# A change to a kernel

A Trainium2 kernel in Tile for eight cores. Each change is traced through the code before it is run; then its result is given, and at the end why.

## The inputs

From the reference program:

~~~python
D_MODEL = 1024
BATCH = 1
SEQ = 256
DEPTH = 2
D_RNN = D_MODEL
N_LRU_BLOCKS = 8
LRU_BLOCK = D_RNN // N_LRU_BLOCKS
CONV_WIDTH = 4
CONV_PAD_LEFT = 1
LRU_C = 8.0
HEAD_DIM = 64
HEADS_PER_GROUP = 4
WINDOWS = (128, 512, 2048)
DILATIONS = (1, 4, 16)
N_GROUPS = len(WINDOWS)
N_ATT_HEADS = N_GROUPS * HEADS_PER_GROUP
ATT_WIDTH = N_ATT_HEADS * HEAD_DIM
ATT_OUT = HEADS_PER_GROUP * HEAD_DIM
ROT_DIM = HEAD_DIM // 4
ROPE_THETA = 500000.0
BAND_BLOCK = 64
N_BRANCHES = 2
IN_WIDTH = 2 * D_RNN + 3 * ATT_WIDTH + N_BRANCHES * D_MODEL
D_FF = 2816
N_EXPERTS = 8
TOP_K = 2
D_EXPERT = 3584
N_DENSE = (DEPTH + 1) // 2
N_MOE = DEPTH // 2
RMS_EPS = 1e-6
kernel_name = "hybrid_rglru_dilated_attn_moe_encoder"
_drawn_inputs = setup_float32
def setup_float32(seed: int = 0) -> dict:
    key = jax.random.key(0)
    ks = jax.random.split(key, 24)
    f32 = jnp.float32
    def nrm(k, shape, fan_in):
        return jax.random.normal(k, shape, f32) * (fan_in ** -0.5)
    u = jax.random.uniform(ks[10], (DEPTH, 2, D_RNN), f32, 0.9, 0.999)
    a0 = u ** (1.0 / LRU_C)
    lru_lambda = jnp.log(a0) - jnp.log1p(-a0)
    return {
        "x": jax.random.normal(ks[0], (BATCH, SEQ, D_MODEL), f32),
        "norm_mix_g": 1.0 + 0.02 * jax.random.normal(ks[1], (DEPTH, D_MODEL), f32),
        "w_in": nrm(ks[2], (DEPTH, D_MODEL, IN_WIDTH), D_MODEL),
        "conv_w": nrm(ks[3], (DEPTH, CONV_WIDTH, D_RNN), CONV_WIDTH),
        "conv_b": 0.02 * jax.random.normal(ks[4], (DEPTH, D_RNN), f32),
        "w_rgate": nrm(ks[5], (DEPTH, 2, N_LRU_BLOCKS, LRU_BLOCK, LRU_BLOCK), LRU_BLOCK),
        "b_rgate": 0.02 * jax.random.normal(ks[6], (DEPTH, 2, D_RNN), f32),
        "w_igate": nrm(ks[7], (DEPTH, 2, N_LRU_BLOCKS, LRU_BLOCK, LRU_BLOCK), LRU_BLOCK),
        "b_igate": 0.02 * jax.random.normal(ks[8], (DEPTH, 2, D_RNN), f32),
        "lru_lambda": lru_lambda,
        "w_proj_lru": nrm(ks[11], (DEPTH, D_RNN, D_MODEL), D_RNN),
        "w_proj_att": nrm(ks[12], (DEPTH, ATT_OUT, D_MODEL), ATT_OUT),
        "w_out": nrm(ks[13], (DEPTH, D_MODEL, D_MODEL), D_MODEL),
        "norm_ffn_g": 1.0 + 0.02 * jax.random.normal(ks[14], (DEPTH, D_MODEL), f32),
        "w_dense_gate": nrm(ks[15], (N_DENSE, D_MODEL, D_FF), D_MODEL),
        "w_dense_up": nrm(ks[16], (N_DENSE, D_MODEL, D_FF), D_MODEL),
        "w_dense_down": nrm(ks[17], (N_DENSE, D_FF, D_MODEL), D_FF),
        "w_router": nrm(ks[18], (N_MOE, D_MODEL, N_EXPERTS), D_MODEL),
        "w_exp_gate": nrm(ks[19], (N_MOE, N_EXPERTS, D_MODEL, D_EXPERT), D_MODEL),
        "w_exp_up": nrm(ks[20], (N_MOE, N_EXPERTS, D_MODEL, D_EXPERT), D_MODEL),
        "w_exp_down": nrm(ks[21], (N_MOE, N_EXPERTS, D_EXPERT, D_MODEL), D_EXPERT),
        "final_norm_g": 1.0 + 0.02 * jax.random.normal(ks[22], (D_MODEL,), f32),
    }
def setup_float32(seed=0):
    import zlib
    import numpy as np
    out = dict(_drawn_inputs(seed))
    spreads = {}
    factors = {'b_rgate': 3.326, 'b_igate': 2.945, 'final_norm_g': 2.824}
    for name, (base, spread) in spreads.items():
        noise = np.random.default_rng([zlib.crc32(name.encode()), seed]).standard_normal(out[name].shape)
        drawn = base * np.exp(spread * noise) if base else spread * noise
        out[name] = __import__('jax').numpy.asarray(drawn.astype(out[name].dtype))
    for name, factor in factors.items():
        out[name] = (out[name] * factor).astype(out[name].dtype)
    return out
def setup_inputs():
    return {k: jnp.asarray(v).astype(jnp.bfloat16) for k, v in setup_float32(0).items()}
~~~

## The kernel

This version passes the check below. Parts that the changes do not touch are left out, as marked.

~~~python
import numpy as np
from concourse import mybir
import concourse.bass as bass
BF = mybir.dt.bfloat16
F32 = mybir.dt.float32
I32 = mybir.dt.int32
U32 = mybir.dt.uint32
ACTF = mybir.ActivationFunctionType
ALU = mybir.AluOpType
AX = mybir.AxisListType
G8 = [list(range(8))]
ALL = ("core_a", "core_b", "hbm")
EPS = 1e-6
DEPTH = 4
def input_shard_spec():
    return {
        "conv_w": (None, None, ALL),
        "conv_b": (None, ALL),
        "w_rgate": (None, None, ALL, None, None),
        "b_rgate": (None, None, ALL),
        "w_igate": (None, None, ALL, None, None),
        "b_igate": (None, None, ALL),
# ... lines 23 to 35 left out
    }
def _tables():
    pos = np.arange(256, dtype=np.float32)
    inv = (np.float32(500000.0) ** (-np.arange(0, 16, 2, dtype=np.float32) / np.float32(16))).astype(np.float32)
# ... lines 40 to 56 left out
        for tp in range(2):
# ... lines 58 to 62 left out
class Arena:
    def __init__(self, pool, start, size):
        self.pool, self.at, self.end = pool, start, start + size
    def tile(self, shape, dt, name):
        n = int(np.prod(shape[1:])) * (2 if dt == BF else 4)
        n = (n + 31) // 32 * 32
        t = self.pool.tile(list(shape), dt, name=name, offset=self.at)
        self.at += n
        assert self.at <= self.end, (name, self.at, self.end)
        return t
def kernel(tc, ins, outs):
# ... lines 74 to 91 left out
    ):
        KB = 1024
        mm = nc.tensor.matmul
# ... lines 95 to 101 left out
        def load(dst, src):
            i = nc.sync.dma_start(out=dst, in_=src)
            if len(loads) >= DEPTH:
                tc.add_manual_dep(
                    i.ins,
                    loads[-DEPTH].ins.name,
                    mybir.DependencyInfo(mybir.DependencyClass.Sync, mybir.DependencyReason.DATA),
                    reason="bounded queue",
                )
            loads.append(i)
            return i
        ident = C.tile([128, 128], BF, name="ident")
        identf = C.tile([128, 128], F32, name="identf")
        tri = C.tile([128, 128], BF, name="tri")
        iota = C.tile([128, 256], BF, name="iota")
        ones = C.tile([128, 128], BF, name="ones")
        core = C.tile([128, 98], F32, name="core")
        NROW = 25
        prow = C.tile([NROW, 128], BF, name="prow")
        par = C.tile([128, NROW], F32, name="par")
        pay = C.tile([128, 146], F32, name="pay")
        xnG = C.tile([128, 8, 146], F32, name="xnG")
        R0 = Arena(M, 56 * KB, 56 * KB)
        RD = Arena(M, 112 * KB, 56 * KB)
        RX = Arena(M, 168 * KB, 27 * KB)
        def wset(a, l):
            return dict(
                xy=a.tile([128, 8, 2, 128], BF, f"wxy{l}"),
                gg=a.tile([128, 8, 2, 128], BF, f"wgg{l}"),
                q=a.tile([128, 8, 256], BF, f"wq{l}"),
                q0=a.tile([128, 8, 64], BF, f"wq0{l}"),
                gate=a.tile([128, 4, 128], BF, f"wgate{l}"),
                pl=a.tile([128, 8, 128], BF, f"wpl{l}"),
                pa=a.tile([64, 4, 128], BF, f"wpa{l}"),
                o=a.tile([128, 8, 128], BF, f"wo{l}"),
            )
        W0 = wset(R0, 0)
        fg = R0.tile([128, 8, 352], BF, "fg")
        fu = R0.tile([128, 8, 352], BF, "fu")
        fd = R0.tile([128, 3, 1024], BF, "fd")
        def rset(a1, a2, l):
            return dict(
                rx=a1.tile([128, 2, 8, 64], BF, f"rx{l}"),
                att=a1.tile([64, 8, 128], BF, f"attG{l}"),
                xg=a1.tile([128, 8, 256], BF, f"xgG{l}"),
                st=a1.tile([128, 8, 2], F32, f"stG{l}"),
                lru=a2.tile([128, 8, 256], BF, f"lruG{l}"),
                m=a2.tile([128, 8, 256], BF, f"mG{l}"),
            )
        GR0 = rset(R0, R0, 0)
        xT = [R0.tile([128, 256], F32, "xT0")] + [C.tile([128, 256], F32, name=f"xT{i}") for i in range(1, 4)]
        W1 = wset(RX, 1)
        GR1 = rset(RD, RX, 1)
        frx = RD.tile([128, 8, 256], BF, "frx")
        mask = RD.tile([128, 3, 256], BF, "mask")
        convd = RD.tile([128, 8, 128], BF, "convd")
        actbase = RD.at
        x = ins["x"][0]
        xn = [M.tile([128, 1024], BF, name=f"xn{t}", offset=t * 2 * KB) for t in range(2)]
        xo = M.tile([128, 2, 128], BF, name="xo", offset=4 * KB)
        xs = [M.tile([128, 1024], BF, name=f"xs{t}", offset=(5 + 2 * t) * KB) for t in range(2)]
        prow0 = C.tile([8, 128], BF, name="prow0")
        nc.sync.dma_start(out=ident[:], in_=d_id[:, :])
        for t in range(2):
            load(xn[t][:], x[t * 128 : (t + 1) * 128, :])
        nc.scalar.dma_start(out=prow0[:], in_=ins["norm_mix_g"][0].rearrange("(k p) -> k p", p=128))
        wr = C.tile([128, 8], BF, name="wr")
        gfb = C.tile([128, 128], BF, name="gfb")
        def small_loads():
            sd = nc.sync.dma_start
            sd(out=mask[:].rearrange("p a b -> p (a b)"), in_=d_mask[bass.ds(spid % 2, 1), :, :].rearrange("o p f -> (o p) f"))
            sd(out=xo[:], in_=x[:, bass.ds(spid * 128, 128)].rearrange("(t p) c -> p t c", p=128))
            sd(out=wr[:], in_=ins["w_router"][0])
            sd(out=gfb[:], in_=ins["final_norm_g"].rearrange("(o c) -> o c", o=1).to_broadcast([128, 128]))
            sd(out=identf[:], in_=d_idf[:, :])
            sd(out=tri[:], in_=d_tri[:, :])
            sd(out=iota[:], in_=d_iota[:, :])
        def load_w(W, l):
            w = ins["w_in"][l].rearrange("(k p) f -> p k f", p=128)
            H = (slice(0, 4), slice(4, 8))
# ... lines 182 to 219 left out
        ed = ins["w_exp_down"][0, 0].rearrange("(k p) f -> p k f", p=128)
        def load_gu(src, dst):
            for qt in range(4):
                for k in range(8):
                    c = slice(qt * 896, qt * 896 + 896)
                    load(dst[:, k, c], src[:, k, c])
        with order:
            mhalf = C.tile([128, 2], F32, name="mhalf")
            nc.vector.memset(mhalf[:], -0.5)
            warm = C.tile([128, 1], F32, name="warm")
            two = C.tile([128, 1], F32, name="two")
            nc.vector.memset(two[:], 2.0)
            nc.scalar.preload_act_table_set("natural_log_exp_and_others")
            def rsqrt(o, i):
                nc.vector.tensor_scalar(o, i, 1024 * EPS, None, ALU.add)
                nc.gpsimd.tensor_tensor(o, o, mhalf[:, 0 : o.shape[-1]], ALU.pow)
            nc.vector.memset(ones[:], 1.0)
            def keep_warm(n):
                ps = PA.tile([128, 512], F32, name="pa")
                for _ in range(n):
                    mm(ps[:], lhsT=ones[:], rhs=ones[:].unsqueeze(1).to_broadcast([128, 4, 128]), start=True, stop=True)
            keep_warm(4)
            A = Arena(M, actbase, 168 * KB - actbase)
            hT = A.tile([128, 8, 256], BF, "hT")
            act_after_hn = A.at
            rr = C.tile([128, 8], F32, name="rr")
            pp0 = PST.tile([128, 1024], BF, name="tp")
            nc.tensor.transpose(pp0[:, 0:8], prow0[:], ident[0:8, 0:8])
            gm0 = C.tile([128, 8], F32, name="gm0")
# ... lines 249 to 252 left out
            for t in range(2):
                pt = PA.tile([128, 512], F32, name="pa")[:].bitcast(BF)
# ... lines 255 to 266 left out
            rsqrt(rr[:, 2:4], rr[:, 0:2])
            def conv_diag(l):
                for j in range(4 * l, 4 * l + 4):
                    nc.vector.tensor_scalar(convd[:, j, :], ident[:], par[:, j : j + 1], None, ALU.mult)
            g32 = C.tile([128, 3], F32, name="g32")
            hb = C.tile([128, 8], F32, name="hb")
            sp = C.tile([128, 3, 4], F32, name="sp")
            sp4 = C.tile([128, 4], F32, name="sp4")
            gfin = C.tile([128, 128], F32, name="gfin")
            def params():
                pp = PST.tile([128, 1024], BF, name="tp")
# ... lines 278 to 289 left out
            def late_params():
                nc.vector.tensor_scalar(g32[:], par[:, 22:25], 32.0, None, ALU.mult)
                nc.vector.tensor_scalar(gfin[:], gfb[:], 32.0, None, ALU.mult)
                conv_diag(1)
                po = PST.tile([128, 1024], BF, name="tp")
                for t in range(2):
                    nc.tensor.transpose(po[:, t * 128 : (t + 1) * 128], xo[:, t, :], ident[:])
                nc.scalar.copy(xT[0][:], po[:, 0:256])
            wg = M.tile([128, 8, 3584], BF, name="wg", offset=0)
            load_gu(eg, wg)
            def rows_to_cols_a(rst, A):
                dg = A.tile([128, 2, 2, 128], BF, "dg")
                for t in range(2):
                    nc.vector.tensor_scalar(dg[:, 0, t, :], ident[:], rst[:, t : t + 1], None, ALU.mult)
                for t in range(2):
                    nc.vector.scalar_tensor_tensor(dg[:, 1, t, :], ident[:], rst[:, t : t + 1], dg[:, 0, t, :], ALU.mult, ALU.subtract)
                return dg
            def rows_to_cols_b(dg, A):
                rb = A.tile([128, 256], F32, "rb")
                pr2 = PA.tile([128, 512], F32, name="pa")
                for i in range(2):
                    mm(pr2[:, 0:256], lhsT=ones[:], rhs=dg[:, i, :, :].rearrange("p t f -> p (t f)"), start=i == 0, stop=i == 1)
                nc.scalar.copy(rb[:], pr2[:, 0:256])
                return rb
            def finish_stats(R, A):
                rs = A.tile([128, 4], F32, "rs")
                nc.vector.tensor_reduce(rs[:, 0:2], R["st"][:].rearrange("p r s -> p s r"), axis=AX.X, op=ALU.add)
                rsqrt(rs[:, 2:4], rs[:, 0:2])
                return rs[:, 2:4]
            def mixer(l, W, R, cc, sems, hT, xin, xout, gnext):
                A = Arena(M, act_after_hn, 168 * KB - act_after_hn)
                rst = rr[:, 2:4] if l == 0 else finish_stats(R, A)
                rx = R["rx"]
                snd = A.tile([128, 4, 2, 2, 64], BF, "snd")
                pqs = []
                for t in range(2):
                    pq = PA.tile([128, 512], F32, name="pa")
# ... lines 327 to 330 left out
                for t in range(2):
# ... lines 332 to 335 left out
                    m1 = A.tile([128, 4, 16], F32, f"m1{t}")
                    m2 = A.tile([128, 4, 2, 8], F32, f"m2{t}")
# ... lines 338 to 348 left out
                )
                cc.wait_inc(sems[0], 16, acquire=[rx[:]])
                px = PA.tile([128, 512], F32, name="pa")
                for k in range(8):
                    mm(px[:, 0:256], lhsT=W["xy"][:, k, 0, :], rhs=hT[:, k, :], start=k == 0, stop=k == 7)
                rb = rows_to_cols_b(rows_to_cols_a(rst, A), A)
                p0 = PA.tile([128, 512], F32, name="pa")
                for k in range(8):
                    mm(p0[:, 0:64], lhsT=hT[:, k, bass.ds((tpid % 2) * 128, 128)], rhs=W["q0"][:, k, :], start=k == 0, stop=k == 7)
                ro = A.tile([128, 2], F32, "ro")
# ... lines 359 to 361 left out
                xp = A.tile([128, 264], BF, "xp")
# ... lines 363 to 367 left out
                q0 = A.tile([128, 64], BF, "q0")
                q0s = A.tile([128, 64], F32, "q0s")
                nc.scalar.activation(out=q0s[:], in_=p0[:, 0:64], func=ACTF.Copy, scale=ro[:, 1:2])
                r1 = A.tile([128, 16], F32, "r1")
                r2 = A.tile([128, 2, 8], F32, "r2")
# ... lines 373 to 377 left out
                py = PA.tile([128, 512], F32, name="pa")
                def y_part(ks):
                    for k in ks:
                        mm(py[:, 0:256], lhsT=W["xy"][:, k, 1, :], rhs=hT[:, k, :], start=k == 0, stop=k == 7)
                pc = PA.tile([128, 512], F32, name="pa")
# ... lines 383 to 385 left out
                xc = A.tile([128, 256], BF, "xc")
                xcf = A.tile([128, 256], F32, "xcf")
                nc.scalar.activation(out=xc[:], in_=pc[:, 0:256], func=ACTF.Identity, bias=par[:, 8 + l : 9 + l])
                nc.vector.tensor_scalar(xcf[:], pc[:, 0:256], par[:, 8 + l : 9 + l], None, ALU.add)
                pg = PSS.tile([128, 1536], F32, name="ps")
# ... lines 391 to 394 left out
                tg = A.tile([128, 4, 256], F32, "tgate")
# ... lines 396 to 400 left out
                ge = A.tile([128, 4, 256], F32, "ge")
                nc.vector.tensor_tensor(ge[:, 3, :], py[:, 0:256], rb[:], ALU.mult)
                la = A.tile([128, 2, 256], F32, "la")
# ... lines 404 to 407 left out
                av = A.tile([128, 2, 256], F32, "av")
                th = A.tile([128, 2, 256], F32, "th")
                e2 = A.tile([128, 2, 256], F32, "e2")
# ... lines 411 to 414 left out
                pt = PST.tile([128, 1024], BF, name="tp")
                qk = A.tile([128, 6, 128], BF, "qk")
# ... lines 417 to 425 left out
                S = PSS.tile([128, 1536], F32, name="ps")
# ... lines 427 to 432 left out
                ix = A.tile([128, 2, 256], F32, "ix")
# ... lines 434 to 440 left out
                sm = A.tile([128, 4], F32, "sm")
                nc.vector.tensor_reduce(sm[:, 0:1], Sv, axis=AX.XY, op=ALU.max, negate=True)
                nc.vector.scalar_tensor_tensor(ge[:, 2, :], ge[:, 1, :], 1.0, ge[:, 3, :], ALU.add, ALU.mult)
                P = A.tile([128, 3, 256], BF, "P")
# ... lines 445 to 448 left out
                pgg = PA.tile([128, 512], F32, name="pa")
# ... lines 450 to 453 left out
                dgs = A.tile([128, 128], BF, "dgs")
                nc.vector.tensor_scalar(dgs[:], ident[:], sm[:, 2:3], None, ALU.mult)
                nc.vector.tensor_tensor(ix[:], ix[:], tp1[:], ALU.mult)
                hh = A.tile([128, 2, 256], F32, "hh")
                nc.vector.tensor_tensor_scan(hh[:, 0, :], av[:, 0, :], ix[:, 0, :], 0.0, ALU.mult, ALU.add)
                keep_warm(4)
                pt2 = PSS.tile([128, 1536], F32, name="ps")
                for i in range(6):
                    mm(pt2[:, i * 128 : (i + 1) * 128], lhsT=P[:, i // 2, (i % 2) * 128 : (i % 2 + 1) * 128], rhs=dgs[:], start=True, stop=True)
                PT = A.tile([128, 6, 128], BF, "PT")
# ... lines 464 to 466 left out
                pat = PA.tile([128, 512], F32, name="pa")
                for i in range(6):
                    mm(pat[0:64, 0:128], lhsT=rx[:, i % 2, 5 + i // 2, :], rhs=PT[:, i, :], start=i == 0, stop=i == 5)
                attb = A.tile([64, 128], BF, "attb")
# ... lines 471 to 473 left out
                lru = A.tile([128, 256], BF, "lru")
                nc.vector.scalar_tensor_tensor(lru[:], hh[:, 0, :], 0.5, ge[:, 2, :], ALU.mult, ALU.mult)
                cc.remote_dma_broadcast_einops(R["lru"][:], lru[:], remote_sem=sems[1], repeat="R p f -> S p R f")
                cc.remote_dma_broadcast_einops(R["att"][:], attb[:], remote_sem=sems[2], repeat="R p f -> S p R f")
                cc.wait_inc(sems[2], 16, acquire=[R["att"][:]])
                cc.wait_inc(sems[1], 16, acquire=[R["lru"][:]])
                if l == 0:
                    late_params()
                keep_warm(10)
                B = Arena(M, tg_at, 8 * KB)
                tb = B.tile([128, 2, 256], F32, "tb")
# ... lines 485 to 488 left out
                xg0 = B.tile([128, 256], F32, "xg0")
                nc.gpsimd.tensor_scalar(xg0[:], xin[:], g32[:, gnext : gnext + 1], None, ALU.mult)
                gh = B.tile([128, 1], F32, "gh")
                nc.gpsimd.tensor_scalar(gh[:], g32[:, gnext : gnext + 1], 0.5, None, ALU.mult)
                pb = PA.tile([128, 512], F32, name="pa")
                for h in range(4):
                    mm(pb[:, 256:512], lhsT=W["pa"][:, h, :], rhs=R["att"][:, 2 * h : 2 * h + 2, :].rearrange("p a b -> p (a b)"), start=h == 0, stop=h == 3)
                pb2 = PA.tile([128, 512], F32, name="pa")
                for k in range(8):
                    mm(pb2[:, 0:256], lhsT=W["pl"][:, k, :], rhs=R["lru"][:, k, :], start=k == 0, stop=k == 7)
                mg = B.tile([128, 2, 256], F32, "mg")
                nc.vector.scalar_tensor_tensor(mg[:, 1, :], tb[:, 1, :], 1.0, pb[:, 256:512], ALU.add, ALU.mult)
                nc.vector.scalar_tensor_tensor(mg[:, 0, :], tb[:, 0, :], 1.0, pb2[:, 0:256], ALU.add, ALU.mult)
                mb = B.tile([128, 256], BF, "mb")
                nc.vector.tensor_tensor(mb[:], mg[:, 0, :], mg[:, 1, :], ALU.add)
                cc.remote_dma_broadcast_einops(R["m"][:], mb[:], remote_sem=sems[3], repeat="R p f -> S p R f")
                cc.wait_inc(sems[3], 16, acquire=[R["m"][:]])
                keep_warm(10)
                pw = PA.tile([128, 512], F32, name="pa")
                for k in range(8):
                    mm(pw[:, 0:256], lhsT=W["o"][:, k, :], rhs=R["m"][:, k, :], start=k == 0, stop=k == 7)
                xg = B.tile([128, 256], BF, "xg")
                nc.vector.scalar_tensor_tensor(xg[:], pw[:, 0:256], gh[:, 0:1], xg0[:], ALU.mult, ALU.add)
                nc.vector.scalar_tensor_tensor(xout[:], pw[:, 0:256], 0.5, xin[:], ALU.mult, ALU.add)
                return xg
            def gather(xg, xsl, R, cc, sa, sb):
                A = Arena(M, act_after_hn, 168 * KB - act_after_hn)
                cc.remote_dma_broadcast_einops(R["xg"][:], xg[:], remote_sem=sa, repeat="R p f -> S p R f")
                sq = A.tile([128, 256], BF, "sq")
                nc.scalar.activation(out=sq[:], in_=xsl[:], func=ACTF.Square)
                pr = PA.tile([128, 512], F32, name="pa")
                for t in range(2):
                    mm(pr[:, t : t + 1], lhsT=sq[:, t * 128 : (t + 1) * 128], rhs=ones[:, 0:1], start=True, stop=True)
                st = A.tile([128, 2], F32, "st")
                nc.scalar.copy(st[:], pr[:, 0:2])
                cc.remote_dma_broadcast_einops(R["st"][:], st[:], remote_sem=sb, repeat="R p f -> S p R f")
                keep_warm(9)
                cc.wait_inc(sa, 16, acquire=[R["xg"][:]])
                cc.wait_inc(sb, 16, acquire=[R["st"][:]])
            shared = [GR0[k][:] for k in GR0] + [GR1[k][:] for k in GR1] + [frx[:], xnG[:]]
            with tc.collective(replica_groups=G8, shared_outs=shared, sems=14) as cc:
                sm = cc.sems
                xg = mixer(0, W0, GR0, cc, sm[0:4], hT, xT[0], xT[1], 0)
                gather(xg, xT[1], GR0, cc, sm[4], sm[5])
                A = Arena(M, act_after_hn + 4 * KB, 164 * KB - act_after_hn)
                hN = GR0["xg"]
                fh = A.tile([128, 3, 256], BF, "fh")
                pfs = []
                rb = None
                for m in range(3):
                    n = 128 if m < 2 else 96
                    pf = PA.tile([128, 512], F32, name="pa")
# ... lines 541 to 545 left out
                    zz = A.tile([128, 256], F32, f"fz{m}")
                    tt = A.tile([128, 256], F32, f"ft{m}")
# ... lines 548 to 551 left out
                xg0 = A.tile([128, 256], F32, "fxg0")
                nc.gpsimd.tensor_scalar(xg0[:], xT[1][:], g32[:, 2:3], None, ALU.mult)
                gh = A.tile([128, 1], F32, "fgh")
                nc.gpsimd.tensor_scalar(gh[:], g32[:, 2:3], 0.5, None, ALU.mult)
                fs = A.tile([128, 8, 256], BF, "fsnd")
                for j in range(0, 8, 2):
                    pd = PA.tile([128, 512], F32, name="pa")
                    for jj in range(2):
                        for m in range(3):
                            n = 128 if m < 2 else 96
                            mm(pd[:, jj * 256 : (jj + 1) * 256], lhsT=fd[0:n, m, (j + jj) * 128 : (j + jj + 1) * 128], rhs=fh[0:n, m, :], start=m == 0, stop=m == 2)
                    dst = fs[:, j : j + 2, :].rearrange("p a b -> p (a b)")
                    if j % 4 == 0:
                        nc.scalar.copy(dst, pd[:])
                    else:
                        nc.vector.tensor_copy(dst, pd[:])
                cc.remote_dma_broadcast_einops(frx[:], fs[:], remote_sem=sm[6], rearrange="R p S f -> S p R f")
                cc.wait_inc(sm[6], 16, acquire=[frx[:]])
                keep_warm(10)
                pd = PA.tile([128, 512], F32, name="pa")
                for k in range(8):
                    mm(pd[:, 0:256], lhsT=ident[:], rhs=frx[:, k, :], start=k == 0, stop=k == 7)
                fy = A.tile([128, 256], F32, "fy")
                nc.vector.tensor_tensor(fy[:], pd[:, 0:256], rb[:], ALU.mult)
                xg = A.tile([128, 256], BF, "fxg")
                nc.vector.scalar_tensor_tensor(xg[:], fy[:], gh[:, 0:1], xg0[:], ALU.mult, ALU.add)
                nc.vector.scalar_tensor_tensor(xT[2][:], fy[:], 0.5, xT[1][:], ALU.mult, ALU.add)
                wu = M.tile([128, 8, 3584], BF, name="wu", offset=56 * KB)
                load_gu(eu, wu)
                gather(xg, xT[2], GR1, cc, sm[7], sm[8])
                xg = mixer(1, W1, GR1, cc, sm[9:13], GR1["xg"], xT[2], xT[3], 1)
                A = Arena(M, act_after_hn, 168 * KB - act_after_hn)
                A = Arena(M, act_after_hn, 168 * KB - act_after_hn)
                xlo = A.tile([128, 256], BF, "xlo")
                xf3 = A.tile([128, 256], F32, "xf3")
                nc.vector.tensor_scalar(xf3[:], xT[3][:], g32[:, 1:2], None, ALU.mult)
                nc.vector.tensor_tensor(xlo[:], xf3[:], xg[:], ALU.subtract)
                sq = A.tile([128, 256], BF, "sq2")
                nc.scalar.activation(out=sq[:], in_=xT[3][:], func=ACTF.Square)
                pt = PST.tile([128, 1024], BF, name="tp")
                pl = PA.tile([128, 512], F32, name="pa")
                for t in range(2):
                    ts = slice(t * 128, (t + 1) * 128)
                    nc.tensor.transpose(pt[:, ts], xg[:, ts], ident[:])
                for t in range(2):
                    ts = slice(t * 128, (t + 1) * 128)
                    mm(pl[:, t * 9 : t * 9 + 8], lhsT=xg[:, ts], rhs=wr[:], start=True, stop=False)
                    mm(pl[:, t * 9 : t * 9 + 8], lhsT=xlo[:, ts], rhs=wr[:], start=False, stop=True)
                    mm(pl[:, t * 9 + 8 : t * 9 + 9], lhsT=sq[:, ts], rhs=ones[:, 0:1], start=True, stop=True)
                nc.scalar.copy(pay[:, 0:128].bitcast(BF), pt[:, 0:256])
                nc.vector.tensor_copy(pay[:, 128:146], pl[:, 0:18])
                cc.remote_dma_broadcast_einops(xnG[:], pay[:], remote_sem=sm[13], repeat="R p f -> S p R f")
                cc.wait_inc(sm[13], 16, acquire=[xnG[:]])
            wd = M.tile([128, 28, 1024], BF, name="wd", offset=112 * KB)
            for k in range(0, 28, 2):
                load(wd[:, k : k + 2, :], ed[:, k : k + 2, :])
            L = Arena(M, 168 * KB, 27 * KB)
            heT = L.tile([128, 28, 256], BF, "heT")
            XeT = L.tile([128, 8, 256], BF, "XeT")
            x3n = L.tile([128, 2, 128], F32, "x3n")
            Sc = L.tile([128, 2, 256], BF, "Sc")
            tE = [L.tile([128, 256], F32, f"tE{i}") for i in range(2)]
            yT = L.tile([128, 8, 256], BF, "yT")
# ... lines 615 to 618 left out
            oh = L2.tile([128, 2, 256], BF, "oh")
            ohw = L.tile([128, 2, 256], BF, "ohw")
            pes = [PA.tile([128, 2, 256], F32, name="pa") for i in range(4)]
# ... lines 622 to 626 left out
            rt = C.tile([128, 64], F32, name="rt")
            ssum = C.tile([128, 2, 9], F32, name="ssum")
            v8 = C.tile([128, 2, 8], F32, name="v8")
            i8 = C.tile([128, 2, 8], U32, name="i8")
# ... lines 631 to 640 left out
            eqv = eq.rearrange("p (t i) -> p t i", t=2)
            nc.vector.tensor_scalar(eqv, i8[:, :, 0:2], core[:, 96:97], None, ALU.is_equal)
            sel = C.tile([128, 2], BF, name="sel")
            nc.vector.tensor_tensor(sel[:], eqv[:, :, 0], eqv[:, :, 1], ALU.add)
            ppc = PSS.tile([128, 1536], F32, name="ps")
            ppos = ppc[:, 0:512]
            pcnt = ppc[:, 512:1024]
            mm(ppos[:, 0:2], lhsT=tri[:], rhs=sel[:], start=True, stop=False, skip_group_check=True)
            mm(ppos[:, 1:2], lhsT=ones[:], rhs=sel[:, 0:1], start=False, stop=True, skip_group_check=True)
            mm(pcnt[0:1, 0:1], lhsT=ones[:, 0:1], rhs=sel[:, 0:1], start=True, stop=False)
            mm(pcnt[0:1, 0:1], lhsT=ones[:, 0:1], rhs=sel[:, 1:2], start=False, stop=True)
            cnt = C.tile([1, 1], I32, name="cnt")
            nc.vector.tensor_scalar(cnt[:], pcnt[0:1, 0:1], 1.0, None, ALU.max)
            nc.vector.tensor_tensor(rt[:, 12:14], v8[:, :, 1], v8[:, :, 0], ALU.subtract)
            nc.vector.tensor_tensor(rt[:, 12:14], rt[:, 12:14], rstd, ALU.mult)
            nc.scalar.activation(out=rt[:, 14:16], in_=rt[:, 12:14], func=ACTF.Exp)
            nc.scalar.preload_act_table_set("silu_and_others")
            nc.vector.tensor_scalar(rt[:, 8:10], sel[:], -512.0, 512.0, ALU.mult, ALU.add)
            nc.vector.tensor_tensor(rt[:, 10:12], rt[:, 8:10], ppos[:, 0:2], ALU.add)
            for t in range(2):
                nc.vector.tensor_scalar(oh[:, t, :], iota[:], rt[:, 10 + t : 11 + t], rt[:, t : t + 1], ALU.is_equal, ALU.mult)
            sh = {}
            for nm, eng in (("pe", nc.tensor), ("act", nc.scalar), ("dve", nc.vector)):
                n = eng.value_load(cnt[0:1, 0:1], min_val=1, max_val=256)
                r1 = eng.shape_register(0)
                eng.move_shape([r1], [[(1, n)]])
                sh[nm] = r1
                if nm == "act" or nm == "dve":
                    r2 = eng.shape_register(1)
                    eng.move_shape([r2], [[(1, n), (256, 2)]])
                    sh[nm + "2"] = r2
            def dyn(ap, r):
                return ap.shape_from_register(sh[r])
            for j in range(4):
# ... lines 675 to 697 left out
            pt = PST.tile([128, 1024], BF, name="tp")
# ... lines 699 to 704 left out
            pn = PSS.tile([128, 1536], F32, name="ps")
            for t in range(2):
                nc.tensor.transpose(pn[:, t * 128 : (t + 1) * 128], xT[3][:, t * 128 : (t + 1) * 128], identf[:])
            nc.vector.tensor_copy(x3n[:].rearrange("p a b -> p (a b)"), pn[:, 0:256])
            TL = Arena(M, 0, 56 * KB)
            yn = TL.tile([128, 2, 1024], BF, "yn")
            for kb in range(4):
                for c in range(8):
# ... lines 713 to 722 left out
                    if kb == 3 and c % 2:
                        j = c // 2
                        if j % 2:
                            nc.scalar.activation(out=dyn(yT[:, 2 * j : 2 * j + 2, :], "act2"), in_=dyn(pe[:], "act2"), func=ACTF.Copy)
                        else:
                            nc.vector.tensor_copy(dyn(yT[:, 2 * j : 2 * j + 2, :], "dve2"), dyn(pe[:], "dve2"))
            ptt = PSS.tile([128, 1536], F32, name="ps")[:].bitcast(BF)
            for j in range(4):
                pt = ptt[:, j * 512 : (j + 1) * 512]
                for hf in range(2):
                    for jj in range(2):
                        c = 2 * j + jj
                        nc.tensor.transpose(pt[:, hf * 256 + jj * 128 : hf * 256 + (jj + 1) * 128], yT[:, c, hf * 128 : (hf + 1) * 128], ident[:])
                if j % 2:
                    nc.scalar.copy(yn[:, :, j * 256 : (j + 1) * 256], pt.rearrange("p (h f) -> p h f", h=2))
                else:
                    nc.vector.tensor_copy(yn[:, :, j * 256 : (j + 1) * 256], pt.rearrange("p (h f) -> p h f", h=2))
            osnd = [TL.tile([128, 8, 128], BF, f"osnd{t}") for t in range(2)]
            orx = [TL.tile([128, 8, 128], BF, f"orx{t}") for t in range(2)]
            fpay = [TL.tile([128, 66], F32, f"fpay{t}") for t in range(2)]
            fG = [TL.tile([128, 8, 66], F32, f"fG{t}") for t in range(2)]
            fin = [TL.tile([128, 1024], BF, f"fin{t}") for t in range(2)]
            x4 = [TL.tile([128, 128], F32, f"x4{t}") for t in range(2)]
            scr = [TL.tile([128, 128], F32, f"scr{t}") for t in range(2)]
            fs2 = [TL.tile([128, 4], F32, f"fs2{t}") for t in range(2)]
            with tc.collective(replica_groups=G8, shared_outs=[o[:] for o in orx + fG], sems=4) as cc:
                sm = cc.sems
                for t in range(2):
                    for q in range(2):
                        ps = PA.tile([128, 512], F32, name="pa")
                        for h in range(2):
                            r = slice(q * 512 + h * 256, q * 512 + h * 256 + 256)
                            for hf in range(2):
                                mm(ps[:, h * 256 : (h + 1) * 256], lhsT=Sc[:, hf, t * 128 : (t + 1) * 128], rhs=yn[:, hf, r], start=hf == 0, stop=hf == 1)
                        dst = osnd[t][:, q * 4 : q * 4 + 4, :].rearrange("p a b -> p (a b)")
                        if q == 0:
                            nc.scalar.copy(dst, ps[:])
                        else:
                            nc.vector.tensor_copy(dst, ps[:])
                    cc.remote_dma_broadcast_einops(orx[t][:], osnd[t][:], remote_sem=sm[t], rearrange="R p S c -> S p R c")
                for t in range(2):
                    cc.wait_inc(sm[t], 16, acquire=[orx[t][:]])
                    pf = PA.tile([128, 512], F32, name="pa")
                    for k in range(8):
# ... lines 767 to 772 left out
                for t in range(2):
                    cc.wait_inc(sm[2 + t], 16, acquire=[fG[t][:]])
                    nc.vector.tensor_reduce(fs2[t][:, 0:1], fG[t][:, :, 64], axis=AX.X, op=ALU.add)
                    rsqrt(fs2[t][:, 1:2], fs2[t][:, 0:1])
                    nc.vector.tensor_scalar(
# ... lines 778 to 781 left out
~~~

## The check

Each version is built for the chip and then run in the instruction-level simulator with its race detector on. The run must end, and the outputs must be finite and agree with the reference within bounds. A version can fail by a data race, a semaphore race, a deadlock, NaN or inf, wrong values, a read of memory that it has not written, or a refusal by the build. The simulator fills memory that was never written with NaN and refuses most reads of bytes that still belong to an earlier tile. Tile gives a tile its slot at its first write; tiles of one tag take their slots in the order in which the code first writes them, while other ready work may be reordered; a deadlock over slots is found when the kernel is built.

## Change 1, to the kernel above

~~~diff
--- before.py
+++ after.py
@@ -143,8 +143,7 @@
             return dict(
                 rx=a1.tile([128, 2, 8, 64], BF, f"rx{l}"),
                 att=a1.tile([64, 8, 128], BF, f"attG{l}"),
-                xg=a1.tile([128, 8, 256], BF, f"xgG{l}"),
-                st=a1.tile([128, 8, 2], F32, f"stG{l}"),
+                xg=a1.tile([128, 8, 260], BF, f"xgG{l}"),
                 lru=a2.tile([128, 8, 256], BF, f"lruG{l}"),
                 m=a2.tile([128, 8, 256], BF, f"mG{l}"),
             )
@@ -166,6 +165,7 @@
             load(xn[t][:], x[t * 128 : (t + 1) * 128, :])
         nc.scalar.dma_start(out=prow0[:], in_=ins["norm_mix_g"][0].rearrange("(k p) -> k p", p=128))
         wr = C.tile([128, 8], BF, name="wr")
+        wrf = C.tile([128, 8], F32, name="wrf")
         gfb = C.tile([128, 128], BF, name="gfb")
         def small_loads():
             sd = nc.sync.dma_start
@@ -289,6 +289,7 @@
                 nc.vector.tensor_scalar(sp4[:], sp[:, 0, :], 4.0, None, ALU.mult)
             def late_params():
                 nc.vector.tensor_scalar(g32[:], par[:, 22:25], 32.0, None, ALU.mult)
+                nc.vector.tensor_copy(wrf[:], wr[:])
                 nc.vector.tensor_scalar(gfin[:], gfb[:], 32.0, None, ALU.mult)
                 conv_diag(1)
                 po = PST.tile([128, 1024], BF, name="tp")
@@ -313,7 +314,7 @@
                 return rb
             def finish_stats(R, A):
                 rs = A.tile([128, 4], F32, "rs")
-                nc.vector.tensor_reduce(rs[:, 0:2], R["st"][:].rearrange("p r s -> p s r"), axis=AX.X, op=ALU.add)
+                nc.vector.tensor_reduce(rs[:, 0:2], R["xg"][:].bitcast(F32)[:, :, 128:130].rearrange("p r s -> p s r"), axis=AX.X, op=ALU.add)
                 rsqrt(rs[:, 2:4], rs[:, 0:2])
                 return rs[:, 2:4]
             def mixer(l, W, R, cc, sems, hT, xin, xout, gnext):
@@ -507,31 +508,33 @@
                 pw = PA.tile([128, 512], F32, name="pa")
                 for k in range(8):
                     mm(pw[:, 0:256], lhsT=W["o"][:, k, :], rhs=R["m"][:, k, :], start=k == 0, stop=k == 7)
-                xg = B.tile([128, 256], BF, "xg")
-                nc.vector.scalar_tensor_tensor(xg[:], pw[:, 0:256], gh[:, 0:1], xg0[:], ALU.mult, ALU.add)
-                nc.vector.scalar_tensor_tensor(xout[:], pw[:, 0:256], 0.5, xin[:], ALU.mult, ALU.add)
+                if l == 0:
+                    xg = B.tile([128, 260], BF, "xg")
+                    nc.vector.scalar_tensor_tensor(xout[:], pw[:, 0:256], 0.5, xin[:], ALU.mult, ALU.add)
+                    nc.vector.scalar_tensor_tensor(xg[:, 0:256], pw[:, 0:256], gh[:, 0:1], xg0[:], ALU.mult, ALU.add)
+                else:
+                    xg = B.tile([128, 256], F32, "xg")
+                    nc.vector.scalar_tensor_tensor(xg[:], pw[:, 0:256], gh[:, 0:1], xg0[:], ALU.mult, ALU.add)
+                    nc.vector.scalar_tensor_tensor(xout[:], pw[:, 0:256], 0.5, xin[:], ALU.mult, ALU.add)
                 return xg
-            def gather(xg, xsl, R, cc, sa, sb):
+            def gather(xg, xsl, R, cc, sa):
                 A = Arena(M, act_after_hn, 168 * KB - act_after_hn)
-                cc.remote_dma_broadcast_einops(R["xg"][:], xg[:], remote_sem=sa, repeat="R p f -> S p R f")
                 sq = A.tile([128, 256], BF, "sq")
                 nc.scalar.activation(out=sq[:], in_=xsl[:], func=ACTF.Square)
                 pr = PA.tile([128, 512], F32, name="pa")
                 for t in range(2):
                     mm(pr[:, t : t + 1], lhsT=sq[:, t * 128 : (t + 1) * 128], rhs=ones[:, 0:1], start=True, stop=True)
-                st = A.tile([128, 2], F32, "st")
-                nc.scalar.copy(st[:], pr[:, 0:2])
-                cc.remote_dma_broadcast_einops(R["st"][:], st[:], remote_sem=sb, repeat="R p f -> S p R f")
-                keep_warm(9)
+                nc.scalar.copy(xg[:, 256:260].bitcast(F32), pr[:, 0:2])
+                cc.remote_dma_broadcast_einops(R["xg"][:], xg[:], remote_sem=sa, repeat="R p f -> S p R f")
+                keep_warm(5)
                 cc.wait_inc(sa, 16, acquire=[R["xg"][:]])
-                cc.wait_inc(sb, 16, acquire=[R["st"][:]])
             shared = [GR0[k][:] for k in GR0] + [GR1[k][:] for k in GR1] + [frx[:], xnG[:]]
-            with tc.collective(replica_groups=G8, shared_outs=shared, sems=14) as cc:
+            with tc.collective(replica_groups=G8, shared_outs=shared, sems=12) as cc:
                 sm = cc.sems
                 xg = mixer(0, W0, GR0, cc, sm[0:4], hT, xT[0], xT[1], 0)
-                gather(xg, xT[1], GR0, cc, sm[4], sm[5])
+                gather(xg, xT[1], GR0, cc, sm[4])
                 A = Arena(M, act_after_hn + 4 * KB, 164 * KB - act_after_hn)
-                hN = GR0["xg"]
+                hN = GR0["xg"][:, :, 0:256]
                 fh = A.tile([128, 3, 256], BF, "fh")
                 pfs = []
                 rb = None
@@ -554,54 +557,64 @@
                 gh = A.tile([128, 1], F32, "fgh")
                 nc.gpsimd.tensor_scalar(gh[:], g32[:, 2:3], 0.5, None, ALU.mult)
                 fs = A.tile([128, 8, 256], BF, "fsnd")
-                for j in range(0, 8, 2):
-                    pd = PA.tile([128, 512], F32, name="pa")
-                    for jj in range(2):
-                        for m in range(3):
-                            n = 128 if m < 2 else 96
-                            mm(pd[:, jj * 256 : (jj + 1) * 256], lhsT=fd[0:n, m, (j + jj) * 128 : (j + jj + 1) * 128], rhs=fh[0:n, m, :], start=m == 0, stop=m == 2)
-                    dst = fs[:, j : j + 2, :].rearrange("p a b -> p (a b)")
-                    if j % 4 == 0:
-                        nc.scalar.copy(dst, pd[:])
-                    else:
-                        nc.vector.tensor_copy(dst, pd[:])
-                cc.remote_dma_broadcast_einops(frx[:], fs[:], remote_sem=sm[6], rearrange="R p S f -> S p R f")
-                cc.wait_inc(sm[6], 16, acquire=[frx[:]])
+                pds = PSS.tile([128, 1536], F32, name="ps")
+                pdl = PA.tile([128, 512], F32, name="pa")
+                pdv = [pds[:, i * 512 : (i + 1) * 512] for i in range(3)] + [pdl[:]]
+                for ms in ((0, 1), (2,)):
+                    for j in range(4):
+                        pd = pdv[j]
+                        for jj in range(2):
+                            for m in ms:
+                                n = 128 if m < 2 else 96
+                                mm(
+                                    pd[:, jj * 256 : (jj + 1) * 256],
+                                    lhsT=fd[0:n, m, (2 * j + jj) * 128 : (2 * j + jj + 1) * 128],
+                                    rhs=fh[0:n, m, :],
+                                    start=m == 0 and jj == 0,
+                                    stop=m == 2,
+                                    skip_group_check=True,
+                                )
+                        if ms[0]:
+                            dst = fs[:, 2 * j : 2 * j + 2, :].rearrange("p a b -> p (a b)")
+                            if j % 2:
+                                nc.scalar.copy(dst, pd)
+                            else:
+                                nc.vector.tensor_copy(dst, pd)
+                cc.remote_dma_broadcast_einops(frx[:], fs[:], remote_sem=sm[5], rearrange="R p S f -> S p R f")
+                cc.wait_inc(sm[5], 16, acquire=[frx[:]])
                 keep_warm(10)
                 pd = PA.tile([128, 512], F32, name="pa")
                 for k in range(8):
                     mm(pd[:, 0:256], lhsT=ident[:], rhs=frx[:, k, :], start=k == 0, stop=k == 7)
                 fy = A.tile([128, 256], F32, "fy")
                 nc.vector.tensor_tensor(fy[:], pd[:, 0:256], rb[:], ALU.mult)
-                xg = A.tile([128, 256], BF, "fxg")
-                nc.vector.scalar_tensor_tensor(xg[:], fy[:], gh[:, 0:1], xg0[:], ALU.mult, ALU.add)
+                xg = A.tile([128, 260], BF, "fxg")
                 nc.vector.scalar_tensor_tensor(xT[2][:], fy[:], 0.5, xT[1][:], ALU.mult, ALU.add)
+                nc.vector.scalar_tensor_tensor(xg[:, 0:256], fy[:], gh[:, 0:1], xg0[:], ALU.mult, ALU.add)
                 wu = M.tile([128, 8, 3584], BF, name="wu", offset=56 * KB)
                 load_gu(eu, wu)
-                gather(xg, xT[2], GR1, cc, sm[7], sm[8])
-                xg = mixer(1, W1, GR1, cc, sm[9:13], GR1["xg"], xT[2], xT[3], 1)
+                gather(xg, xT[2], GR1, cc, sm[6])
+                xg = mixer(1, W1, GR1, cc, sm[7:11], GR1["xg"][:, :, 0:256], xT[2], xT[3], 1)
                 A = Arena(M, act_after_hn, 168 * KB - act_after_hn)
-                A = Arena(M, act_after_hn, 168 * KB - act_after_hn)
-                xlo = A.tile([128, 256], BF, "xlo")
-                xf3 = A.tile([128, 256], F32, "xf3")
-                nc.vector.tensor_scalar(xf3[:], xT[3][:], g32[:, 1:2], None, ALU.mult)
-                nc.vector.tensor_tensor(xlo[:], xf3[:], xg[:], ALU.subtract)
+                xb = A.tile([128, 256], BF, "xb3")
+                nc.scalar.copy(xb[:], xg[:])
                 sq = A.tile([128, 256], BF, "sq2")
                 nc.scalar.activation(out=sq[:], in_=xT[3][:], func=ACTF.Square)
                 pt = PST.tile([128, 1024], BF, name="tp")
                 pl = PA.tile([128, 512], F32, name="pa")
                 for t in range(2):
                     ts = slice(t * 128, (t + 1) * 128)
-                    nc.tensor.transpose(pt[:, ts], xg[:, ts], ident[:])
+                    mm(pl[:, t * 9 : t * 9 + 8], lhsT=xg[:, ts], rhs=wrf[:], start=True, stop=True)
                 for t in range(2):
                     ts = slice(t * 128, (t + 1) * 128)
-                    mm(pl[:, t * 9 : t * 9 + 8], lhsT=xg[:, ts], rhs=wr[:], start=True, stop=False)
-                    mm(pl[:, t * 9 : t * 9 + 8], lhsT=xlo[:, ts], rhs=wr[:], start=False, stop=True)
+                    nc.tensor.transpose(pt[:, ts], xb[:, ts], ident[:])
+                for t in range(2):
+                    ts = slice(t * 128, (t + 1) * 128)
                     mm(pl[:, t * 9 + 8 : t * 9 + 9], lhsT=sq[:, ts], rhs=ones[:, 0:1], start=True, stop=True)
                 nc.scalar.copy(pay[:, 0:128].bitcast(BF), pt[:, 0:256])
                 nc.vector.tensor_copy(pay[:, 128:146], pl[:, 0:18])
-                cc.remote_dma_broadcast_einops(xnG[:], pay[:], remote_sem=sm[13], repeat="R p f -> S p R f")
-                cc.wait_inc(sm[13], 16, acquire=[xnG[:]])
+                cc.remote_dma_broadcast_einops(xnG[:], pay[:], remote_sem=sm[11], repeat="R p f -> S p R f")
+                cc.wait_inc(sm[11], 16, acquire=[xnG[:]])
             wd = M.tile([128, 28, 1024], BF, name="wd", offset=112 * KB)
             for k in range(0, 28, 2):
                 load(wd[:, k : k + 2, :], ed[:, k : k + 2, :])
@@ -642,6 +655,8 @@
             nc.vector.tensor_scalar(eqv, i8[:, :, 0:2], core[:, 96:97], None, ALU.is_equal)
             sel = C.tile([128, 2], BF, name="sel")
             nc.vector.tensor_tensor(sel[:], eqv[:, :, 0], eqv[:, :, 1], ALU.add)
+            nc.vector.tensor_scalar(rt[:, 8:10], sel[:], -512.0, 512.0, ALU.mult, ALU.add)
+            nc.vector.tensor_tensor(rt[:, 12:14], v8[:, :, 1], v8[:, :, 0], ALU.subtract)
             ppc = PSS.tile([128, 1536], F32, name="ps")
             ppos = ppc[:, 0:512]
             pcnt = ppc[:, 512:1024]
@@ -651,14 +666,12 @@
             mm(pcnt[0:1, 0:1], lhsT=ones[:, 0:1], rhs=sel[:, 1:2], start=False, stop=True)
             cnt = C.tile([1, 1], I32, name="cnt")
             nc.vector.tensor_scalar(cnt[:], pcnt[0:1, 0:1], 1.0, None, ALU.max)
-            nc.vector.tensor_tensor(rt[:, 12:14], v8[:, :, 1], v8[:, :, 0], ALU.subtract)
+            nc.vector.tensor_tensor(rt[:, 10:12], rt[:, 8:10], ppos[:, 0:2], ALU.add)
+            for t in range(2):
+                nc.vector.tensor_scalar(oh[:, t, :], iota[:], rt[:, 10 + t : 11 + t], rt[:, t : t + 1], ALU.is_equal, ALU.mult)
             nc.vector.tensor_tensor(rt[:, 12:14], rt[:, 12:14], rstd, ALU.mult)
             nc.scalar.activation(out=rt[:, 14:16], in_=rt[:, 12:14], func=ACTF.Exp)
             nc.scalar.preload_act_table_set("silu_and_others")
-            nc.vector.tensor_scalar(rt[:, 8:10], sel[:], -512.0, 512.0, ALU.mult, ALU.add)
-            nc.vector.tensor_tensor(rt[:, 10:12], rt[:, 8:10], ppos[:, 0:2], ALU.add)
-            for t in range(2):
-                nc.vector.tensor_scalar(oh[:, t, :], iota[:], rt[:, 10 + t : 11 + t], rt[:, t : t + 1], ALU.is_equal, ALU.mult)
             sh = {}
             for nm, eng in (("pe", nc.tensor), ("act", nc.scalar), ("dve", nc.vector)):
                 n = eng.value_load(cnt[0:1, 0:1], min_val=1, max_val=256)
@@ -708,6 +721,20 @@
             nc.vector.tensor_copy(x3n[:].rearrange("p a b -> p (a b)"), pn[:, 0:256])
             TL = Arena(M, 0, 56 * KB)
             yn = TL.tile([128, 2, 1024], BF, "yn")
+            ptt = PSS.tile([128, 1536], F32, name="ps")[:].bitcast(BF)
+            ptl = PST.tile([128, 1024], BF, name="tp")
+            ptv = [ptt[:, i * 1024 : i * 1024 + 512] for i in range(3)] + [ptl[:, 0:512]]
+            def unturn(j):
+                pt = ptv[j]
+                for hf in range(2):
+                    for jj in range(2):
+                        c = 2 * j + jj
+                        nc.tensor.transpose(pt[:, hf * 256 + jj * 128 : hf * 256 + (jj + 1) * 128], yT[:, c, hf * 128 : (hf + 1) * 128], ident[:])
+                dst, src = yn[:, :, j * 256 : (j + 1) * 256], pt.rearrange("p (h f) -> p h f", h=2)
+                if j % 2:
+                    nc.vector.tensor_copy(dst, src)
+                else:
+                    nc.scalar.copy(dst, src)
             for kb in range(4):
                 for c in range(8):
                     pe = pes[c // 2]
@@ -726,17 +753,9 @@
                             nc.scalar.activation(out=dyn(yT[:, 2 * j : 2 * j + 2, :], "act2"), in_=dyn(pe[:], "act2"), func=ACTF.Copy)
                         else:
                             nc.vector.tensor_copy(dyn(yT[:, 2 * j : 2 * j + 2, :], "dve2"), dyn(pe[:], "dve2"))
-            ptt = PSS.tile([128, 1536], F32, name="ps")[:].bitcast(BF)
-            for j in range(4):
-                pt = ptt[:, j * 512 : (j + 1) * 512]
-                for hf in range(2):
-                    for jj in range(2):
-                        c = 2 * j + jj
-                        nc.tensor.transpose(pt[:, hf * 256 + jj * 128 : hf * 256 + (jj + 1) * 128], yT[:, c, hf * 128 : (hf + 1) * 128], ident[:])
-                if j % 2:
-                    nc.scalar.copy(yn[:, :, j * 256 : (j + 1) * 256], pt.rearrange("p (h f) -> p h f", h=2))
-                else:
-                    nc.vector.tensor_copy(yn[:, :, j * 256 : (j + 1) * 256], pt.rearrange("p (h f) -> p h f", h=2))
+                        if j:
+                            unturn(j - 1)
+            unturn(3)
             osnd = [TL.tile([128, 8, 128], BF, f"osnd{t}") for t in range(2)]
             orx = [TL.tile([128, 8, 128], BF, f"orx{t}") for t in range(2)]
             fpay = [TL.tile([128, 66], F32, f"fpay{t}") for t in range(2)]
@@ -747,18 +766,19 @@
             fs2 = [TL.tile([128, 4], F32, f"fs2{t}") for t in range(2)]
             with tc.collective(replica_groups=G8, shared_outs=[o[:] for o in orx + fG], sems=4) as cc:
                 sm = cc.sems
-                for t in range(2):
-                    for q in range(2):
+                for q in range(2):
+                    for t in range(2):
                         ps = PA.tile([128, 512], F32, name="pa")
                         for h in range(2):
                             r = slice(q * 512 + h * 256, q * 512 + h * 256 + 256)
                             for hf in range(2):
                                 mm(ps[:, h * 256 : (h + 1) * 256], lhsT=Sc[:, hf, t * 128 : (t + 1) * 128], rhs=yn[:, hf, r], start=hf == 0, stop=hf == 1)
                         dst = osnd[t][:, q * 4 : q * 4 + 4, :].rearrange("p a b -> p (a b)")
-                        if q == 0:
+                        if t == 0:
                             nc.scalar.copy(dst, ps[:])
                         else:
                             nc.vector.tensor_copy(dst, ps[:])
+                for t in range(2):
                     cc.remote_dma_broadcast_einops(orx[t][:], osnd[t][:], remote_sem=sm[t], rearrange="R p S c -> S p R c")
                 for t in range(2):
                     cc.wait_inc(sm[t], 16, acquire=[orx[t][:]])
@@ -774,6 +794,7 @@
                     cc.wait_inc(sm[2 + t], 16, acquire=[fG[t][:]])
                     nc.vector.tensor_reduce(fs2[t][:, 0:1], fG[t][:, :, 64], axis=AX.X, op=ALU.add)
                     rsqrt(fs2[t][:, 1:2], fs2[t][:, 0:1])
+                for t in range(2):
                     nc.vector.tensor_scalar(
                         fin[t][:].rearrange("p (r c) -> p r c", r=8), fG[t][:].bitcast(BF)[:, :, 0:128], fs2[t][:, 1:2], None, ALU.mult
                     )
~~~

### Trace

1. The diff in order.
- rset: `xg` widens to [128,8,260] BF and `st` goes.
- New `wrf` F32 tile in C, filled in `late_params`.
- `finish_stats` reads an F32 view of `R["xg"]`.
- Mixer tail: `xg` is 260 BF (l=0) or 256 F32 (l=1).
- `gather`: the stats ride in `xg[:, 256:260]`, with one broadcast and one semaphore.
- `sems=12`; `hN` and the second mixer's `hT` become slices.
- FFN down: three PSS banks plus one PA bank, split over m.
- Router: one fp32 matmul per t; `xlo` and `xf3` go, `xb` comes.
- Some `rt` lines move.
- `unturn` moves the yT transposes into the down loop.
- osnd loop order swaps, and the last t loop splits.

2. Space. New `xg` is 8·260·2 = 4160 bytes, a multiple of 32; old `xg` plus `st` was 4096 + 64 = 4160. So R0, and RD up to `actbase`, keep their totals. RX stays at 19456 + 4096 + 4096 = 27648 = 27 KiB exactly. B has 8192 bytes: tb 2048, xg0 1024, gh 32, mg 2048, mb 512, xg at most 1024, in all 6688; lines 485 to 488 are left out. In C, the printed tiles rounded to 32 bytes come to 12,864, and `wrf` makes 12,896. M's arenas reach 199,680 bytes, and the 208 KiB that the Trainium skill calls approximately usable is 212,992, so 13,312 are left and about 416 remain for hidden tiles. The change itself takes 32 bytes, and hidden C tiles cannot be counted.

3. Do the packed stats fit the view? `xg[:, 256:260]` starts at byte 512 of the row, and four BF elements are two F32: a [128,2] destination for `pr[:, 0:2]`. The start is 4-byte aligned because arena offsets are multiples of 32. On the receiver, `bitcast(F32)` makes [128,8,130], and `128:130` is bytes 512 to 519 of each rank's row. The reduce over r gives [128,2], matching `rs[:, 0:2]`. Row r starts at 520r, still a multiple of 4.

4. Are all 260 columns written before the send? Columns 0:256 come from `scalar_tensor_tensor(xg[:, 0:256] ...)` and 256:260 from `nc.scalar.copy`; `remote_dma_broadcast_einops` follows both and reads all of `xg[:]`. The FFN's `fxg` has the same pair of writers. The receiver's `cc.wait_inc(sa, 16, acquire=[R["xg"][:]])` covers the stats bytes too. The send carries F32 halves as BF words, some of which may look like bf16 NaN; a copy moves bits, and the only arithmetic on those bytes is through the F32 view. Whether a finiteness check inspects the BF view of a transfer is not visible.

5. Do the semaphore indices collide? Uses: mixer 0 takes 0 to 3, gather 4, FFN 5, gather 6, mixer 1 `sm[7:11]` = 7 to 10, xnG 11. That is twelve, each with one broadcast and one wait for 16. The removed `sb` wait went with its send.

6. Slicing `GR0["xg"][:, :, 0:256]` gives an AP with row step 260. Printed uses `hT[:, k, :]` and the `bass.ds((tpid % 2) * 128, 128)` slice stay in 0:256, so the stats never enter a matmul there. The FFN's uses at 541 to 545 are left out.

7. Lifetimes. At l=1 `xg` sits in B at `tg_at`, past snd (2048 bytes) and several KiB of other tiles; the later `xb` and `sq2` occupy the first 1024 bytes from `act_after_hn`. No overlap. In gather, `sq` takes 512 bytes there, while `fxg` starts beyond `act_after_hn + 4 KB`. FFN tiles may lie over mixer 0's `xg`; its reader, the broadcast, comes earlier in the code and needs nothing from the FFN, so the slot dependency is acyclic.

8. FFN PSUM. `pds` is 6 KiB: `pdv[0..2]` are one bank each and `pdl` is the fourth. First trip, j=0: jj=0 m=0 has start, clears the bank's bits and overwrites columns 0:256; m=1 adds. jj=1 m=0 has no start: does it add onto stale data? The Trainium skill, on PSUM, says that `first_mm` clears the whole bank on the quadrants written, so columns 256:512 have clear bits and are overwritten; m=1 then adds. j=3 does the same in `pdl`. In the second pass m=2, n=96, adds to both halves with set bits; no start intervenes in that bank. This relies on jj=0 being issued before jj=1. Both use the same `fh[0:n, m, :]`, stand in that order in the code under `with order:`, and TensorE matmuls complete in program order. How `order` binds is left out.

9. Slots there: PA must hold four tiles, since `pes` holds four live ones. `pf` readers precede `fh`, so `pdl` gets a slot without needing its own result. `pds` follows `pt2`, whose printed use ends in mixer 0. The copies of bank j and the matmuls into bank j+1 touch different banks.

10. Router. `xg` F32 and `wrf` F32 are both SBUF operands of one dtype, giving [128,8] in `pl`. `wrf` is written by `late_params` in mixer 0 from `wr`, loaded in `small_loads` beside `gfb`, which the same function reads. Each `pl` group is finished before the next start, and clearing bits leaves data, so columns 0:18 all survive. The value is pw·0.5·g + xin·g, the product that `xg + xlo` approximated. `xb` is written by ACT before its transposes.

11. The `rt` moves: columns 8:10 and 12:14 are now written sooner, but still after `sel` has read `eqv`. `rt[:, 10:12]` needs 8:10 and `ppos`, both earlier. `rstd` multiplies 12:14 after the subtract, and Exp follows.

12. `unturn`. At kb=3: c=1 evacuates j=0, no call; c=3 evacuates j=1 and calls `unturn(0)`, which reads yT chunks 0 and 1, written at c=1; c=7 calls `unturn(2)`; `unturn(3)` follows the loop. Banks: slices at 0, 1024, 2048 BF elements are three separate banks, and `ptl` is a PST bank, all apart from `pes`. `ptt` waits for `pn`, freed by the `x3n` copy before the loop. Columns past n in yT are read as they were in the old order; any fill lies in left-out lines. `yn` covers bytes 0 to 4095, over `wg`; the gate stage precedes the loop, and Tile orders that reuse. Lines 713 to 722 are left out.

13. Tail. With q outside, each `osnd[t]` gets both halves (ACT for t=0, DVE for t=1) before its broadcast. Each `ps` has one reader, so four PA slots turn over. The split last loop keeps `fs2[t]` written before `fin[t]` reads it, and both waits still precede.

14. Weighing. No certain or likely fault emerged. The riskiest new access is the F32 read of the stats inside `R["xg"]`, closed by the `acquire=[R["xg"][:]]` wait after a send that follows `nc.scalar.copy(xg[:, 256:260]...)`. Next is the shared-bank start in the FFN, closed by the bank-wide clear and code order. Leftover doubts are C's hidden total and NaN-looking BF words. The forecast is a pass.

Verdict before the run: it passes the check (chance of passing: 82 in 100).

### Result

The version produced NaN or inf.

~~~text
concourse.bass_interp.WorkerFailure: Worker process crashed during simulation: 5 (exit code 1), 6 (exit code 1), 8 (exit code 1)
Worker 5 raised bass_rust.NonfiniteError: xg_627 has 2 nan elements, 0.006009615384615385%
(The other workers' errors are in this exception's `raised`, and on stderr.)
~~~

## Trying a fix

Step 4 left this open: `xg_627` is a BF view over F32 stats. Two elements at 0.006009615384615385% means 33,280 = 128·260, the packed payload; low F32 halves likely read as NaN. The payload and its receive tile need F32 type, as `pay` and `xnG` have; `fxg` likewise.

~~~diff
--- before.py
+++ after.py
@@ -144,5 +144,5 @@
                 rx=a1.tile([128, 2, 8, 64], BF, f"rx{l}"),
                 att=a1.tile([64, 8, 128], BF, f"attG{l}"),
-                xg=a1.tile([128, 8, 260], BF, f"xgG{l}"),
+                xg=a1.tile([128, 8, 130], F32, f"xgG{l}"),
                 lru=a2.tile([128, 8, 256], BF, f"lruG{l}"),
                 m=a2.tile([128, 8, 256], BF, f"mG{l}"),
@@ -315,5 +315,5 @@
             def finish_stats(R, A):
                 rs = A.tile([128, 4], F32, "rs")
-                nc.vector.tensor_reduce(rs[:, 0:2], R["xg"][:].bitcast(F32)[:, :, 128:130].rearrange("p r s -> p s r"), axis=AX.X, op=ALU.add)
+                nc.vector.tensor_reduce(rs[:, 0:2], R["xg"][:, :, 128:130].rearrange("p r s -> p s r"), axis=AX.X, op=ALU.add)
                 rsqrt(rs[:, 2:4], rs[:, 0:2])
                 return rs[:, 2:4]
@@ -510,7 +510,7 @@
                     mm(pw[:, 0:256], lhsT=W["o"][:, k, :], rhs=R["m"][:, k, :], start=k == 0, stop=k == 7)
                 if l == 0:
-                    xg = B.tile([128, 260], BF, "xg")
+                    xg = B.tile([128, 130], F32, "xg")
                     nc.vector.scalar_tensor_tensor(xout[:], pw[:, 0:256], 0.5, xin[:], ALU.mult, ALU.add)
-                    nc.vector.scalar_tensor_tensor(xg[:, 0:256], pw[:, 0:256], gh[:, 0:1], xg0[:], ALU.mult, ALU.add)
+                    nc.vector.scalar_tensor_tensor(xg[:, 0:128].bitcast(BF), pw[:, 0:256], gh[:, 0:1], xg0[:], ALU.mult, ALU.add)
                 else:
                     xg = B.tile([128, 256], F32, "xg")
@@ -525,5 +525,5 @@
                 for t in range(2):
                     mm(pr[:, t : t + 1], lhsT=sq[:, t * 128 : (t + 1) * 128], rhs=ones[:, 0:1], start=True, stop=True)
-                nc.scalar.copy(xg[:, 256:260].bitcast(F32), pr[:, 0:2])
+                nc.scalar.copy(xg[:, 128:130], pr[:, 0:2])
                 cc.remote_dma_broadcast_einops(R["xg"][:], xg[:], remote_sem=sa, repeat="R p f -> S p R f")
                 keep_warm(5)
@@ -535,5 +535,5 @@
                 gather(xg, xT[1], GR0, cc, sm[4])
                 A = Arena(M, act_after_hn + 4 * KB, 164 * KB - act_after_hn)
-                hN = GR0["xg"][:, :, 0:256]
+                hN = GR0["xg"][:].bitcast(BF)[:, :, 0:256]
                 fh = A.tile([128, 3, 256], BF, "fh")
                 pfs = []
@@ -589,11 +589,11 @@
                 fy = A.tile([128, 256], F32, "fy")
                 nc.vector.tensor_tensor(fy[:], pd[:, 0:256], rb[:], ALU.mult)
-                xg = A.tile([128, 260], BF, "fxg")
+                xg = A.tile([128, 130], F32, "fxg")
                 nc.vector.scalar_tensor_tensor(xT[2][:], fy[:], 0.5, xT[1][:], ALU.mult, ALU.add)
-                nc.vector.scalar_tensor_tensor(xg[:, 0:256], fy[:], gh[:, 0:1], xg0[:], ALU.mult, ALU.add)
+                nc.vector.scalar_tensor_tensor(xg[:, 0:128].bitcast(BF), fy[:], gh[:, 0:1], xg0[:], ALU.mult, ALU.add)
                 wu = M.tile([128, 8, 3584], BF, name="wu", offset=56 * KB)
                 load_gu(eu, wu)
                 gather(xg, xT[2], GR1, cc, sm[6])
-                xg = mixer(1, W1, GR1, cc, sm[7:11], GR1["xg"][:, :, 0:256], xT[2], xT[3], 1)
+                xg = mixer(1, W1, GR1, cc, sm[7:11], GR1["xg"][:].bitcast(BF)[:, :, 0:256], xT[2], xT[3], 1)
                 A = Arena(M, act_after_hn, 168 * KB - act_after_hn)
                 xb = A.tile([128, 256], BF, "xb3")
~~~

Read as F32, the stats are finite, and a word holding two BF activations takes its exponent from the odd column's finite value, so no word is NaN. Row sizes stay 520 and 4160 bytes, hence all offsets stay. New risk lies in the `bass.ds` slice of a bitcast view and in the left-out uses of `hN`. Later parts of change 1, the split FFN sums and `unturn`, may hide a second fault, though nothing printed points to one. Chance of passing: 85 in 100.

The patched version passed the check.

The pass confirms that typing payload and receive tile F32 stops the NaN report; the patched version was not run on a chip. The patch only quiets the check: the same bytes travel, and the single broadcast is kept. "`xg_627` is a BF view over F32 stats" holds for the send, which reads `xg[:]` as BF; the view that writes the stats is F32. The run tested all hunks together, so none is proven alone.

## Why change 1 failed

The finiteness check judges words by the dtype of the view through which an instruction or a DMA reads them, here BF, since the send reads the BF tile as `xg[:]` with no bitcast. The upper half of a finite fp32 is a finite bf16, while the lower half is raw mantissa bits and may be any pattern. Before the change the sums travelled in a separate F32 `st`.

On a chip only the checker objects: the broadcast copies bytes between equal dtypes, and `finish_stats` reads them as F32.

The trace in hindsight. Step 4 reached the place and let it go: "Whether a finiteness check inspects the BF view of a transfer is not visible." Step 14 carried the question among its "Leftover doubts" under a forecast of a pass. Step 4 took comfort in "a copy moves bits", although the stated check fails a version for NaN or inf.

The odds were never counted. Of the 65,536 patterns of a low half 254 are NaN, so 256 words per core give about one NaN per core per gather if the bits are evenly spread; over eight cores and two gathers a clean run would be very unlikely.

The printed code also showed the safe direction: `pay` is F32 and holds bf16 through `pay[:, 0:128].bitcast(BF)`, and `fG` is F32, read with `.bitcast(BF)`. Change 1 packed the opposite way, and the patched version follows `pay`. Step 3 checked only fit and alignment. The byte sums of step 2 hold on recount.

To carry over. When a change packs fp32 values into a bf16 tile by bitcast and an instruction or a DMA then reads them through a bf16 view, read their low halves as bf16 and count how many can be NaN or inf, since this run counted them as NaN elements in the send's BF view; finite bf16 pairs inside an fp32 tile stay finite.
